# A change to a kernel

A Trainium2 kernel in Tile for eight cores. Each change is traced through the code before it is run; then its result is given, and at the end why.

## The inputs

From the reference program:

~~~python
D_MODEL = 1024
BATCH = 1
SEQ = 1024
DEPTH = 1
GRID_W = 64
CTX_LEN = 256
N_MIXERS = 2
S5_GROUP = 16
S5_GROUPS = D_MODEL // S5_GROUP
S5_STATE = 64
POOL_WINDOWS = (2, 4, 8, 16)
POOL_GROUPS = len(POOL_WINDOWS)
POOL_CH = D_MODEL // POOL_GROUPS
D_FF = 4 * D_MODEL
N_S5 = (DEPTH + N_MIXERS - 1) // N_MIXERS
N_POOL = DEPTH // N_MIXERS
DT_MIN = 1e-3
DT_MAX = 1e-1
EPS = 1e-6
kernel_name = "hybrid_s5_pool_prefix_dit"
_drawn_inputs = setup_float32
def setup_float32(seed: int = 0) -> dict:
    key = jax.random.key(0)
    ks = jax.random.split(key, 32)
    f = jnp.float32
    G, P, H, D = S5_GROUPS, S5_STATE, S5_GROUP, D_MODEL
    def nrm(k, shape, s):
        return jax.random.normal(k, shape, f) * s
    n_idx = jnp.arange(P, dtype=f)
    return {
        "x": nrm(ks[0], (BATCH, SEQ, D), 1.0),
        "c": nrm(ks[1], (BATCH, D), 1.0),
        "ctx": nrm(ks[2], (BATCH, CTX_LEN, D), 1.0),
        "c_ctx": nrm(ks[3], (D,), 1.0),
        "ada_w": nrm(ks[4], (DEPTH, D, 6 * D), 0.5 * D ** -0.5),
        "ada_b": nrm(ks[5], (DEPTH, 6 * D), 0.02),
        "norm1_g": 1.0 + nrm(ks[6], (DEPTH, D), 0.05),
        "norm2_g": 1.0 + nrm(ks[7], (DEPTH, D), 0.05),
        "s5_a_re": -0.5 + nrm(ks[8], (N_S5, 2, G, P), 0.02),
        "s5_a_im": math.pi * n_idx + nrm(ks[9], (N_S5, 2, G, P), 0.02),
        "s5_log_dt": jax.random.uniform(ks[10], (N_S5, 2, G), f,
                                         math.log(DT_MIN), math.log(DT_MAX)),
        "s5_b_re": nrm(ks[11], (N_S5, 2, G, P, H), H ** -0.5),
        "s5_b_im": nrm(ks[12], (N_S5, 2, G, P, H), H ** -0.5),
        "s5_c_re": nrm(ks[13], (N_S5, 2, G, H, P), P ** -0.5),
        "s5_c_im": nrm(ks[14], (N_S5, 2, G, H, P), P ** -0.5),
        "s5_d": nrm(ks[15], (N_S5, D), 1.0),
        "s5_glu_w": nrm(ks[16], (N_S5, D, D), D ** -0.5),
        "s5_glu_b": nrm(ks[17], (N_S5, D), 0.02),
        "pool_w": nrm(ks[18], (N_POOL, POOL_GROUPS, POOL_CH, POOL_CH), POOL_CH ** -0.5),
        "pool_scale": 1.0 + nrm(ks[19], (N_POOL, D), 0.05),
        "mlp_w1": nrm(ks[20], (DEPTH, D, D_FF), D ** -0.5),
        "mlp_b1": nrm(ks[21], (DEPTH, D_FF), 0.02),
        "mlp_w2": nrm(ks[22], (DEPTH, D_FF, D), D_FF ** -0.5),
        "mlp_b2": nrm(ks[23], (DEPTH, D), 0.02),
        "final_g": 1.0 + nrm(ks[24], (D,), 0.05),
    }
def setup_float32(seed=0):
    import zlib
    import numpy as np
    out = dict(_drawn_inputs(seed))
    spreads = {}
    factors = {'ctx': 8.0,
     'c_ctx': 8.0,
     'norm1_g': 8.0,
     's5_a_re': 8.0,
     's5_log_dt': 2.743,
     's5_b_re': 3.328,
     's5_b_im': 3.302,
     's5_c_re': 3.281,
     's5_c_im': 3.147,
     's5_glu_b': 8.0,
     'mlp_b1': 6.183,
     'mlp_b2': 8.0}
    for name, (base, spread) in spreads.items():
        noise = np.random.default_rng([zlib.crc32(name.encode()), seed]).standard_normal(out[name].shape)
        drawn = base * np.exp(spread * noise) if base else spread * noise
        out[name] = __import__('jax').numpy.asarray(drawn.astype(out[name].dtype))
    for name, factor in factors.items():
        out[name] = (out[name] * factor).astype(out[name].dtype)
    return out
def setup_inputs():
    return {k: jnp.asarray(v).astype(jnp.bfloat16) for k, v in setup_float32(0).items()}
~~~

## The kernel

This version passes the check below. Parts that the changes do not touch are left out, as marked.

~~~python
import math
import numpy as np
from concourse import mybir
import concourse.bass as bass
from concourse.libnrt import PhysicalAddress, get_dma_mask_from_physical, logical_to_physical_core_id
BF = mybir.dt.bfloat16
F32 = mybir.dt.float32
U32 = mybir.dt.uint32
I32 = mybir.dt.int32
AF = mybir.ActivationFunctionType
ALU = mybir.AluOpType
AX = mybir.AxisListType
ALL = ("core_a", "core_b", "hbm")
GROUPS = [list(range(8))]
TWO_PI = 6.2831845
RND = 12582912.0
def input_shard_spec():
    g = (None, None, ALL)
    return {
        "x": (None, None, ALL),
        "ctx": (None, None, ALL),
        "s5_a_re": g, "s5_a_im": g, "s5_log_dt": g,
        "s5_b_re": g, "s5_b_im": g, "s5_c_re": g, "s5_c_im": g,
        "s5_d": (None, ALL),
        "norm1_g": (None, ALL),
    }
def _consts():
    p = np.arange(128)
    ident = np.eye(128, dtype=np.float32)
    sel = (p[:, None] % 16 == p[None, :] % 16).astype(np.float32)
    mask = (p[:, None] // 16 == np.arange(8)[None, :]).astype(np.float32)
    expo = np.zeros((128, 16), np.float32)
    s8 = np.arange(8)
    expo[:64, :8], expo[64:, :8] = s8 + 1, 8 - s8
    expo[:64, 8:], expo[64:, 8:] = 7 - s8, s8
    q = np.broadcast_to(np.arange(160, dtype=np.float32), (128, 160))
    return np.ascontiguousarray(np.concatenate([ident, sel, mask, expo, q, np.full((128, 1), math.pi / 2, np.float32), np.full((128, 1), 1e-6, np.float32)], 1))
def kernel(tc, ins, outs):
    nc = tc.nc
    out = outs[0]
    V, S, P, T, Y = nc.vector, nc.scalar, nc.gpsimd, nc.tensor, nc.sync
    SYNC = mybir.DependencyInfo(mybir.DependencyClass.Sync, mybir.DependencyReason.DATA)
    NOSYNC = mybir.DependencyInfo(mybir.DependencyClass.NoSync, mybir.DependencyReason.DATA)
    paced = []
    pool_last = []
    def pch(ins):
        if pool_last:
            tc.add_manual_dep(ins.ins, pool_last[-1], NOSYNC, reason="pool order")
        pool_last.append(ins.ins.name)
        return ins
    def bulk(dst, src):
        d = Y.dma_start(out=dst, in_=src)
        if len(paced) >= 3:
            tc.add_manual_dep(d.ins, paced[-3], SYNC, reason="bulk loads stay short in the queue")
        if paced:
            tc.add_manual_dep(d.ins, paced[-1], NOSYNC, reason="bulk loads in order")
        paced.append(d.ins.name)
        return d
    with tc.sbuf_pool(name="sb", bufs=1) as sb, tc.psum_pool(name="ps", bufs=2) as psp:
        persist = {"cst", "wsrc",  "idb", "GLU", "W1", "fgb", "pc", "glub", "mo", "g1h", "sc2", "gb2", "mda", "md", "xres", "zr", "xT", "zT", "jnk"}
        s5 = tc.sbuf_pool(name="s5", bufs=1)
        cur = [s5.__enter__()]
        def st(name, shape, dt=F32, tag=None, bufs=None):
            kw = {} if bufs is None else {"bufs": bufs}
            return (sb if name in persist else cur[0]).tile(shape, dt, name=name, tag=tag or name, **kw)
        def pt(tag="big", dt=F32):
            n = 512 if dt == F32 else 1024
            return psp.tile([128, n], dt, name="ps_" + tag, tag=tag, bufs={"big": 7, "sm": 1}[tag])
        def warm(n, tag="sm", cols=512):
            wps = pt(tag)
            for _ in range(n):
                T.matmul(wps[:, 0:cols], lhsT=idb[:], rhs=wsrc[:, 0:cols], start=True, stop=True)
        cst_d = nc.inline_tensor(_consts(), name="cst")
        cst = st("cst", [128, 442])
        xch = st("xch", [128, 8, 128], BF)
        cch = st("cch", [128, 2, 128], BF)
        arow = st("arow", [16, 2, 64], BF)
        ldt = st("ldt", [8, 2], BF)
        brow = st("brow", [8, 2, 2, 1024], BF)
        crow = st("crow", [16, 128], BF)
        crw = st("crw", [128, 2, 2, 64], BF)
        S.dma_start(out=arow[0:8], in_=ins["s5_a_re"][0].rearrange("d g p -> g d p"))
        Y.dma_start(out=cst[:], in_=cst_d[:, :])
        S.dma_start(out=arow[8:16], in_=ins["s5_a_im"][0].rearrange("d g p -> g d p"))
        Y.dma_start(out=ldt[:], in_=ins["s5_log_dt"][0].rearrange("d g -> g d"))
        Y.dma_start(out=xch[:], in_=ins["x"][0].rearrange("(k s) c -> k s c", s=8))
        Y.dma_start(out=cch[:], in_=ins["ctx"][0].rearrange("(p j) c -> p j c", j=2))
        Y.dma_start(out=crow[0:8], in_=ins["c"][0].rearrange("(k p) -> k p", p=128))
        Y.dma_start(out=crow[8:16], in_=ins["c_ctx"].rearrange("(k p) -> k p", p=128))
        P.dma_start(out=brow[:, 0], in_=ins["s5_b_re"][0].rearrange("d g p h -> g d (p h)"))
        P.dma_start(out=brow[:, 1], in_=ins["s5_b_im"][0].rearrange("d g p h -> g d (p h)"))
        P.dma_start(out=crw[:, 0], in_=ins["s5_c_re"][0].rearrange("d g h p -> (g h) d p"))
        vrow = st("vrow", [4, 128], BF)
        P.dma_start(out=vrow[2:3, :], in_=ins["norm1_g"][:, :])
        P.dma_start(out=vrow[3:4, :], in_=ins["s5_d"][:, :])
        P.dma_start(out=crw[:, 1], in_=ins["s5_c_im"][0].rearrange("d g h p -> (g h) d p"))
        GLU = st("GLU", [128, 8, 1024], BF)
        def load_glu(i):
            bulk(GLU[:, 2 * i:2 * i + 2, :], ins["s5_glu_w"][0, 256 * i:256 * i + 256, :].rearrange("(k p) c -> p k c", p=128))
        load_glu(0)
        pid = Y.partition_id()
        ada1 = st("ada1", [128, 8, 2, 128], BF)
        def load_ada1(v):
            return Y.dma_start(
                out=ada1[:, :, v, :],
                in_=ins["ada_w"][0, :, bass.ds(pid * 128 + v * 1024, 128)].rearrange("(k p) c -> p k c", p=128))
        load_ada1(0)
        Y.dma_start(out=vrow[0:2, :], in_=ins["ada_b"][0, 0:2048].rearrange("(v c) -> v c", v=2)[:, bass.ds(pid * 128, 128)])
        ident = cst[:, 0:128]
        sel = cst[:, 128:256]
        mask = cst[:, 256:264]
        expo = cst[:, 264:280]
        qi = cst[:, 280:440]
        hpi = cst[:, 440:441]
        eps = cst[:, 441:442]
        lane = tc.manual_schedule(engines={mybir.EngineType.DVE, mybir.EngineType.Activation, mybir.EngineType.PE})
        lane.__enter__()
        jnk = st("jnk", [128, 512], BF)
        CP = st("CP", [128, 2, 8, 17, 16], BF)
        V.memset(jnk[:].bitcast(U32), 0)
        S.activation(out=jnk[:, 0:1], in_=jnk[:, 1:2], func=AF.Exp)
        idb = st("idb", [128, 128], BF)
        wsrc = st("wsrc", [128, 512], BF)
        V.memset(wsrc[:].bitcast(U32), 0)
        V.tensor_copy(idb[:], ident)
        ldx = st("ldx", [8, 2, 64], BF)
        V.tensor_copy(ldx[:], ldt[:].unsqueeze(2).to_broadcast([8, 2, 64]))
        idn = st("idn", [128, 128], BF)
        V.tensor_scalar(out=idn[:], in0=ident, scalar1=-1.0, scalar2=None, op0=ALU.mult)
        jb = st("jb", [128, 128], BF)
        V.tensor_copy(jb[:], ident[:, ::-1])
        aps = pt("sm")
        T.matmul(aps[:, 0:16], lhsT=arow[:].rearrange("g d p -> g (d p)"), rhs=idb[0:16, 0:16], start=True, stop=True)
        T.matmul(aps[:, 16:24], lhsT=ldx[:].rearrange("g d p -> g (d p)"), rhs=idb[0:8, 0:8], start=True, stop=True)
        dt_ = st("dt", [128, 8])
        S.activation(out=dt_[:], in_=aps[:, 16:24], func=AF.Exp)
        par = st("par", [128, 16])
        V.tensor_copy(par[:], aps[:, 0:16])
        are, aim = par[:, 0:8], par[:, 8:16]
        ssq = st("ssq", [128, 10])
        jnk2 = st("jnk2", [128, 8, 128], BF, "U")
        def sq(i, eng=V):
            src = xch[:, i, :] if i < 8 else cch[:, i - 8, :]
            if eng is S:
                S.activation(out=jnk[:, 128 * (i % 4):128 * (i % 4) + 128], in_=src, func=AF.Square, accum_out=ssq[:, i:i + 1])
            else:
                return V.scalar_tensor_tensor(out=jnk2[:, i % 8], in0=src, scalar=1.0, in1=src, op0=ALU.mult, op1=ALU.mult, accum_out=ssq[:, i:i + 1])
        den, t8 = st("den", [128, 8]), st("t8", [128, 8])
        dare, turn = st("dare", [128, 8]), st("turn", [128, 8])
        f8, r8 = st("f8", [128, 8]), st("r8", [128, 8])
        pwm = st("pwm", [128, 16, 8])
        AN = 128 + 8
        ang, rr, pabs = st("ang", [128, AN]), st("rr", [128, AN]), st("pabs", [128, AN])
        V.tensor_tensor(out=dare[:], in0=are, in1=dt_[:], op=ALU.mult)
        V.scalar_tensor_tensor(out=turn[:], in0=aim, scalar=1.0 / (2.0 * math.pi), in1=dt_[:], op0=ALU.mult, op1=ALU.mult)
        V.tensor_tensor(out=den[:], in0=are, in1=are, op=ALU.mult)
        V.tensor_scalar(out=f8[:], in0=turn[:], scalar1=8.0, scalar2=None, op0=ALU.mult)
        V.tensor_tensor(out=t8[:], in0=aim, in1=aim, op=ALU.mult)
        V.tensor_scalar(out=r8[:], in0=f8[:], scalar1=RND, scalar2=RND, op0=ALU.add, op1=ALU.subtract)
        V.tensor_tensor(out=pwm[:], in0=expo.unsqueeze(2).to_broadcast([128, 16, 8]), in1=dare[:].unsqueeze(1).to_broadcast([128, 16, 8]), op=ALU.mult)
        V.tensor_tensor(out=f8[:], in0=f8[:], in1=r8[:], op=ALU.subtract)
        V.tensor_tensor(out=ang[:, 0:128].rearrange("p (e g) -> p e g", g=8), in0=expo.unsqueeze(2).to_broadcast([128, 16, 8]),
                        in1=turn[:].unsqueeze(1).to_broadcast([128, 16, 8]), op=ALU.mult)
        V.tensor_scalar(out=ang[:, 128:136], in0=turn[:], scalar1=0.5, scalar2=None, op0=ALU.mult)
        sq(0)
        V.tensor_scalar(out=rr[:], in0=ang[:], scalar1=RND, scalar2=RND, op0=ALU.add, op1=ALU.subtract)
        sq(1)
        V.tensor_tensor(out=ang[:], in0=ang[:], in1=rr[:], op=ALU.subtract)
        sq(2)
        V.scalar_tensor_tensor(out=pabs[:], in0=ang[:], scalar=-1.0, in1=ang[:], op0=ALU.mult, op1=ALU.max)
        sq(3)
        sq(4)
        sq(5)
        ssql = sq(9)
        qa, qr = st("qa", [128, 8, 160]), st("qr", [128, 8, 160])
        pch(P.tensor_tensor(out=qa[:], in0=f8[:].unsqueeze(2).to_broadcast([128, 8, 160]), in1=qi.unsqueeze(1).to_broadcast([128, 8, 160]), op=ALU.mult))
        th = st("th", [128, 8])
        S.activation(out=th[:], in_=dare[:], func=AF.Tanh, scale=0.5)
        mag8 = st("mag8", [128, 8])
        S.activation(out=mag8[:], in_=dare[:], func=AF.Exp, scale=8.0)
        pmag = st("pmag", [128, 16, 8])
        S.activation(out=pmag[:], in_=pwm[:], func=AF.Exp)
        sq(6, S)
        aps2 = pt("sm")
        T.matmul(aps2[:, 0:16], lhsT=crow[:], rhs=idb[0:16, 0:16], start=True, stop=True)
        sq(7, S)
        sq(8, S)
        thc = st("thc", [128, 16])
        S.activation(out=thc[:], in_=aps2[:, 0:16], func=AF.Tanh, scale=0.5)
        S.activation(out=jnk[:, 0:1], in_=thc[:, 0:1], func=AF.Sin, scale=0.0)
        omt = st("omt", [128, 8])
        V.tensor_tensor(out=den[:], in0=den[:], in1=t8[:], op=ALU.add)
        V.tensor_scalar(out=omt[:], in0=th[:], scalar1=-0.5, scalar2=0.5, op0=ALU.mult, op1=ALU.add)
        V.reciprocal(out=den[:], in_=den[:])
        V.reciprocal(out=omt[:], in_=omt[:])
        em1 = st("em1", [128, 8])
        V.tensor_tensor(out=em1[:], in0=th[:], in1=omt[:], op=ALU.mult)
        ssqa = st("ssqa", [128, 8, 10])
        with tc.collective(replica_groups=GROUPS, shared_outs=[ssqa[:]], sems=1) as cc:
            (rv,) = cc.sems
            with tc.high_priority():
                inc = cc.remote_dma_broadcast_einops(ssqa[:], ssq[:], remote_sem=rv, repeat="R p f -> S p R f")
            strig = cc.last_trigger.ins.name
            cc.wait_inc(rv, inc, acquire=[ssqa[:]])
        bbp = st("bbp", [128, 2, 8, 48], BF)
        pch(P.memset(bbp[:].rearrange("p r g h -> p (r g h)").bitcast(U32), 0))
        MG = st("MG", [128, 8, 160])
        pch(P.tensor_copy(MG[:], mag8[:].unsqueeze(2).to_broadcast([128, 8, 160])))
        pch(P.memset(MG[:, :, 0:1], 0.0))
        a1 = load_ada1(1)
        tc.add_manual_dep(a1.ins, ssql.ins.name, SYNC, reason="sums of squares go first")
        paced.append(a1.ins.name)
        ada2 = st("ada2", [128, 8, 512], BF)
        def load_ada2(i):
            bulk(ada2[:, 4 * i:4 * i + 4], ins["ada_w"][0, 512 * i:512 * i + 512, bass.ds(pid * 512 + 2048, 512)].rearrange("(k p) c -> p k c", p=128))
        load_glu(1)
        load_ada2(0)
        load_ada2(1)
        load_glu(2)
        prow = st("prow", [96, 128], BF)
        for lo, hi, src in ((0, 8, ins["s5_glu_b"][0]), (8, 16, ins["mlp_b2"][0]), (16, 24, ins["norm2_g"][0]), (24, 56, ins["mlp_b1"][0]),
                            (56, 88, ins["ada_b"][0, 2048:6144]), (88, 96, ins["final_g"])):
            Y.dma_start(out=prow[lo:hi], in_=src.rearrange("(k p) -> k p", p=128))
        load_glu(3)
        W1 = st("W1", [128, 8, 4096], BF)
        for j in range(11):
            bulk(W1[:, :, 256 * j:256 * j + 256], ins["mlp_w1"][0, :, 256 * j:256 * j + 256].rearrange("(k p) c -> p k c", p=128))
        xT = st("xT", [128, 8, 128], BF)
        bcp = [pt(), pt()]
        bps = bcp[0]
        bv = bps[:, 0:256].rearrange("p (r g h) -> p r g h", r=2, g=8)
        for ri in range(2):
            for h in range(16):
                T.matmul(bv[:, ri, :, h], lhsT=brow[:, ri].rearrange("g d (p h) -> g d p h", h=16)[:, :, :, h], rhs=idb[0:8, 0:8], start=True, stop=True)
        cps = bcp[1]
        for ri in range(2):
            T.matmul(cps[:, ri * 128:ri * 128 + 128], lhsT=crw[:, ri].rearrange("q d p -> q (d p)"), rhs=idb[:], start=True, stop=True)
        cfh = st("cfh", [128, 16])
        V.tensor_scalar(out=cfh[:], in0=aps2[:, 0:16], scalar1=0.5, scalar2=None, op0=ALU.mult)
        sil = st("sil", [128, 8, 2], BF)
        V.scalar_tensor_tensor(out=sil[:].rearrange("p k v -> p v k"), in0=thc[:].rearrange("p (v k) -> p v k", v=2), scalar=1.0,
                               in1=cfh[:].rearrange("p (v k) -> p v k", v=2), op0=ALU.add, op1=ALU.mult)
        warm(8, "big")
        mps = pt("sm")
        T.matmul(mps[:, 8:12], lhsT=vrow[:], rhs=idb[0:4, 0:4], start=True, stop=True)
        for v in range(2):
            for k in range(8):
                T.matmul(mps[:, 2 * v:2 * v + 2], lhsT=ada1[:, k, v, :], rhs=sil[:, k, :], start=(k == 0), stop=(k == 7))
        psin, pcos = st("psin", [128, AN]), st("pcos", [128, AN])
        S.activation(out=psin[:], in_=ang[:], func=AF.Sin, scale=TWO_PI)
        S.activation(out=pcos[:], in_=pabs[:], func=AF.Sin, scale=-TWO_PI, bias=hpi)
        pre, pim = st("pre", [128, 16, 8]), st("pim", [128, 16, 8])
        V.tensor_tensor(out=pim[:], in0=pmag[:], in1=psin[:, 0:128].rearrange("p (e g) -> p e g", g=8), op=ALU.mult)
        V.tensor_tensor(out=pre[:], in0=pmag[:], in1=pcos[:, 0:128].rearrange("p (e g) -> p e g", g=8), op=ALU.mult)
        V.tensor_scalar(out=qr[:], in0=qa[:], scalar1=RND, scalar2=RND, op0=ALU.add, op1=ALU.subtract)
        pch(P.tensor_tensor(out=qa[:], in0=qr[:], in1=qa[:], op=ALU.subtract))
        pch(P.memset(CP[:].rearrange("p r g e h -> p (r g e h)").bitcast(U32), 0))
        csb = st("csb", [128, 2, 8, 16], BF)
        csn = st("csn", [128, 2, 8, 16], BF)
        PX = {}
        def expand(nm, eng):
            lo = 8 if nm[0] == "W" else 0
            t = pre if nm[1] == "r" else pim
            PX[nm] = st("PX" + nm, [128, 8, 8, 16], BF)
            src = t[:, lo:lo + 8, :].rearrange("p e g -> p g e").unsqueeze(3).to_broadcast([128, 8, 8, 16])
            if eng is S:
                S.copy(PX[nm][:], src)
            else:
                eng.tensor_copy(PX[nm][:], src)
        expand("Wi", S)
        expand("Wr", S)
        expand("Cr", S)
        expand("Ci", S)
        S.activation(out=qr[:], in_=qa[:], func=AF.Abs)
        def spread(ap):
            return ap.unsqueeze(2).to_broadcast([128, 8, 8, 16])
        nre, nim = st("nre", [128, 8]), st("nim", [128, 8])
        kre, kim = st("kre", [128, 8]), st("kim", [128, 8])
        ssum, rstd = st("ssum", [128, 10]), st("rstd", [128, 10])
        hx, ya = st("hx", [128, 10]), st("ya", [128, 10])
        t8b = st("t8b", [128, 8])
        tb = st("tb", [128, 2, 2, 8, 16])
        bb = bbp[:, :, :, 16:32]
        def spread16(ap):
            return ap.unsqueeze(2).to_broadcast([128, 8, 16])
        vcol, mcol = st("vcol", [128, 4]), st("mcol", [128, 5])
        V.tensor_copy(nim[0:64, :], pim[0:64, 0, :])
        V.tensor_copy(nim[64:128, :], pim[64:128, 7, :])
        V.tensor_tensor(out=nre[0:64, :], in0=em1[0:64, :], in1=pcos[0:64, 0:8], op=ALU.mult)
        V.tensor_tensor(out=nre[64:128, :], in0=em1[64:128, :], in1=pcos[64:128, 56:64], op=ALU.mult)
        V.tensor_tensor(out=t8[:], in0=psin[:, 128:136], in1=psin[:, 128:136], op=ALU.mult)
        V.tensor_tensor(out=nim[:], in0=nim[:], in1=den[:], op=ALU.mult)
        V.scalar_tensor_tensor(out=nre[:], in0=t8[:], scalar=-2.0, in1=nre[:], op0=ALU.mult, op1=ALU.add)
        V.tensor_copy(csb[:].rearrange("p r g h -> p (r g h)"), cps[:, 0:256])
        V.tensor_tensor(out=nre[:], in0=nre[:], in1=den[:], op=ALU.mult)
        V.tensor_reduce(out=ssum[:], in_=ssqa[:].rearrange("p r f -> p f r"), axis=AX.X, op=ALU.add)
        V.tensor_tensor(out=kre[:], in0=nre[:], in1=are, op=ALU.mult)
        V.tensor_tensor(out=t8[:], in0=nim[:], in1=aim, op=ALU.mult)
        V.tensor_scalar(out=ssum[:], in0=ssum[:], scalar1=1.0 / 1024.0, scalar2=1e-6, op0=ALU.mult, op1=ALU.add)
        V.tensor_tensor(out=kim[:], in0=nim[:], in1=are, op=ALU.mult)
        V.tensor_tensor(out=t8b[:], in0=nre[:], in1=aim, op=ALU.mult)
        V.tensor_scalar(out=ya[:].bitcast(I32), in0=ssum[:].bitcast(I32), scalar1=1, scalar2=None, op0=ALU.logical_shift_right)
        V.tensor_tensor(out=kre[:], in0=kre[:], in1=t8[:], op=ALU.add)
        V.tensor_scalar(out=hx[:], in0=ssum[:], scalar1=-0.5, scalar2=None, op0=ALU.mult)
        V.tensor_scalar(out=rstd[:].bitcast(I32), in0=ya[:].bitcast(I32), scalar1=-1, scalar2=0x5F3759DF, op0=ALU.mult, op1=ALU.add)
        V.tensor_tensor(out=kim[:], in0=kim[:], in1=t8b[:], op=ALU.subtract)
        V.tensor_tensor(out=ya[:], in0=rstd[:], in1=rstd[:], op=ALU.mult)
        V.tensor_tensor(out=tb[:, 0, 0], in0=bv[:, 0], in1=spread16(kre[:]), op=ALU.mult)
        V.tensor_tensor(out=ya[:], in0=ya[:], in1=hx[:], op=ALU.mult)
        V.tensor_tensor(out=tb[:, 0, 1], in0=bv[:, 1], in1=spread16(kre[:]), op=ALU.mult)
        V.scalar_tensor_tensor(out=rstd[:], in0=ya[:], scalar=1.5, in1=rstd[:], op0=ALU.add, op1=ALU.mult)
        V.tensor_tensor(out=tb[:, 1, 0], in0=bv[:, 0], in1=spread16(kim[:]), op=ALU.mult)
        V.tensor_tensor(out=ya[:], in0=rstd[:], in1=rstd[:], op=ALU.mult)
        V.tensor_tensor(out=tb[:, 1, 1], in0=bv[:, 1], in1=spread16(kim[:]), op=ALU.mult)
        V.tensor_tensor(out=ya[:], in0=ya[:], in1=hx[:], op=ALU.mult)
        V.tensor_tensor(out=bb[:, 1], in0=tb[:, 0, 1], in1=tb[:, 1, 0], op=ALU.add)
        V.scalar_tensor_tensor(out=rstd[:], in0=ya[:], scalar=1.5, in1=rstd[:], op0=ALU.add, op1=ALU.mult)
        V.tensor_tensor(out=bb[:, 0], in0=tb[:, 0, 0], in1=tb[:, 1, 1], op=ALU.subtract)
        V.tensor_tensor(out=ya[:], in0=rstd[:], in1=rstd[:], op=ALU.mult)
        V.tensor_tensor(out=ya[:], in0=ya[:], in1=hx[:], op=ALU.mult)
        V.tensor_copy(vcol[:], mps[:, 8:12])
        V.scalar_tensor_tensor(out=rstd[:], in0=ya[:], scalar=1.5, in1=rstd[:], op0=ALU.add, op1=ALU.mult)
        V.tensor_scalar(out=mcol[:, 0:2], in0=mps[:, 2:4], scalar1=vcol[:, 1:2], scalar2=1.0, op0=ALU.add, op1=ALU.add)
        V.tensor_scalar(out=mcol[:, 2:4], in0=mps[:, 0:2], scalar1=vcol[:, 0:1], scalar2=None, op0=ALU.add)
        V.tensor_copy(mcol[:, 4:5], vcol[:, 3:4])
        V.tensor_scalar(out=mcol[:, 0:2], in0=mcol[:, 0:2], scalar1=vcol[:, 2:3], scalar2=None, op0=ALU.mult)
        ct = [st("ct%d" % i, [128, 8, 8, 16], BF) for i in range(2)]
        pch(P.tensor_scalar(out=csn[:], in0=csb[:], scalar1=-1.0, scalar2=None, op0=ALU.mult))
        pch(P.tensor_copy(CP[:, 0, :, 8, :], csb[:, 0]))
        pch(P.tensor_copy(CP[:, 1, :, 8, :], csn[:, 1]))
        pch(P.tensor_tensor(out=ct[0][:], in0=spread(csb[:, 0]), in1=PX["Cr"][:], op=ALU.mult))
        pch(P.tensor_tensor(out=PX["Cr"][:], in0=spread(csn[:, 1]), in1=PX["Cr"][:], op=ALU.mult))
        pch(P.tensor_tensor(out=ct[1][:], in0=spread(csb[:, 1]), in1=PX["Ci"][:], op=ALU.mult))
        mm = st("mm", [128, 5, 8])
        V.tensor_tensor(out=mm[:], in0=mask.unsqueeze(1).to_broadcast([128, 5, 8]), in1=mcol[:].unsqueeze(2).to_broadcast([128, 5, 8]), op=ALU.mult)
        warm(7, "big")
        xps = pt("sm")
        T.matmul(xps[:, 0:40], lhsT=sel, rhs=mm[:].rearrange("p v g -> p (v g)"), start=True, stop=True)
        warm(7, "big")
        mex = st("mex", [128, 5, 8])
        WP = [st("WP%d" % w, [128, 8, 8, 16], BF) for w in range(2)] + [None, None]
        xs, cs = st("xs", [128, 8, 8, 16], BF), st("cs", [128, 8, 2, 16], BF)
        def norm(i, eng=V):
            src, dst = xch[:, i, :].rearrange("p (g h) -> p g h", h=16), xs[:, :, i, :]
            if eng is V:
                V.tensor_scalar(out=dst, in0=src, scalar1=rstd[:, i:i + 1], scalar2=None, op0=ALU.mult)
            else:
                S.activation(out=dst, in_=src, func=AF.Identity, scale=rstd[:, i:i + 1])
        for i in (1, 2, 4, 5, 7):
            norm(i, S)
        V.tensor_tensor(out=WP[1][:], in0=spread(bb[:, 1]), in1=PX["Wi"][:], op=ALU.mult)
        norm(0)
        WP[2] = PX["Wi"]
        V.tensor_tensor(out=WP[2][:], in0=spread(bb[:, 0]), in1=PX["Wi"][:], op=ALU.mult)
        V.tensor_copy(mex[:].rearrange("p v g -> p (v g)"), xps[:, 0:40])
        norm(3)
        norm(6)
        V.tensor_tensor(out=WP[0][:], in0=spread(bb[:, 0]), in1=PX["Wr"][:], op=ALU.mult)
        for j in range(2):
            V.tensor_scalar(out=cs[:, :, j, :], in0=cch[:, j, :].rearrange("p (g h) -> p g h", h=16), scalar1=rstd[:, 8 + j:9 + j], scalar2=None, op0=ALU.mult)
        U = st("U", [128, 8, 192], BF)
        ups = [pt("big", BF) for _ in range(2)]
        for g in range(8):
            T.transpose(ups[g % 2][:, 64 * (g - g % 2):64 * (g - g % 2) + 128], xs[:, g].rearrange("p s h -> p (s h)"), idb[:])
        cps2 = pt("sm")
        cv = cps2[:, 0:256].rearrange("p (g k) -> p g k", g=8)
        for g in range(8):
            for q in range(4):
                T.matmul(cv[32 * q:32 * q + 32, g, :], lhsT=cs[:, g].rearrange("p j h -> p (j h)"), rhs=idb[:, q::4], start=True, stop=True)
        ctmp = st("ctmp", [128, 8, 32])
        WP[3] = PX["Wr"]
        V.tensor_tensor(out=WP[3][:], in0=spread(bb[:, 1]), in1=PX["Wr"][:], op=ALU.mult)
        V.tensor_tensor(out=ctmp[:], in0=cv, in1=mex[:, 1, :].unsqueeze(2).to_broadcast([128, 8, 32]), op=ALU.mult)
        QC, QQ = st("QC", [128, 8, 160], BF), st("QQ", [128, 2, 8, 160], BF)
        S.activation(out=QC[:], in_=qr[:], func=AF.Sin, scale=-TWO_PI, bias=hpi)
        for g in range(1, 8, 2):
            S.activation(out=U[:, g, 32:160], in_=ups[1][:, 64 * g - 64:64 * g + 64], func=AF.Identity, scale=mex[:, 0, g:g + 1], bias=mex[:, 2, g:g + 1])
        S.activation(out=QQ[:, 1], in_=qa[:], func=AF.Sin, scale=-TWO_PI)
        WT = st("WT", [128, 8, 2, 128], BF)
        for g2 in range(4):
            wps = pt()
            for gi in range(2):
                g = 2 * g2 + gi
                for ri in range(2):
                    o = wps[:, (gi * 2 + ri) * 128:(gi * 2 + ri) * 128 + 128]
                    T.matmul(o, lhsT=WP[2 * ri][:, g].rearrange("p s h -> p (s h)"), rhs=idb[:], start=True, stop=False)
                    T.matmul(o, lhsT=WP[2 * ri + 1][:, g].rearrange("p s h -> p (s h)"), rhs=(idn if ri == 0 else idb)[:], start=False, stop=True)
            S.copy(WT[:, 2 * g2:2 * g2 + 2].rearrange("p g r d -> p (g r d)"), wps[:])
        V.tensor_tensor(out=U[:, :, 0:32], in0=ctmp[:], in1=mex[:, 3, :].unsqueeze(2).to_broadcast([128, 8, 32]), op=ALU.add)
        for g in range(0, 8, 2):
            V.tensor_scalar(out=U[:, g, 32:160], in0=ups[0][:, 64 * g:64 * g + 128], scalar1=mex[:, 0, g:g + 1], scalar2=mex[:, 2, g:g + 1], op0=ALU.mult, op1=ALU.add)
            if g == 0:
                V.tensor_copy(U[:, :, 160:192], U[:, :, 0:32])
        CL = st("CL", [128, 2, 8, 8, 16], BF)
        V.tensor_tensor(out=CL[:, 1], in0=spread(csn[:, 0]), in1=PX["Ci"][:], op=ALU.mult)
        def pad(ri, d, eng):
            hs, lo = (slice(0, 64), 9) if d == 0 else (slice(64, 128), 0)
            i = eng(out=CP[hs, ri, :, lo:lo + 8, :], in_=CL[hs, ri])
            if eng == P.tensor_copy:
                pch(i)
        Dg = st("Dg", [128, 8, 32], BF)
        pch(P.tensor_tensor(out=Dg[:], in0=ident[:, 0:32].unsqueeze(1).to_broadcast([128, 8, 32]), in1=mex[:, 4, :].unsqueeze(2).to_broadcast([128, 8, 32]), op=ALU.mult))
        mps2 = pt("sm")
        for b in range(4):
            for k in range(8):
                T.matmul(mps2[:, b:b + 1], lhsT=ada2[:, k, 128 * b:128 * b + 128], rhs=sil[:, k, 0:1], start=(k == 0), stop=(k == 7))
        VS = st("VS", [128, 2, 8, 160], BF, "qr")
        for g in range(8):
            vp = pt()
            for ri in range(2):
                T.matmul(vp[0:64, 160 * ri:160 * ri + 160], lhsT=WT[:, g, ri, 0:64], rhs=U[:, g, 0:160], start=True, stop=True)
                T.matmul(vp[64:128, 160 * ri:160 * ri + 160], lhsT=WT[:, g, ri, 64:128], rhs=U[:, g, 191:31:-1], start=True, stop=True)
            S.copy(VS[:, :, g, :], vp[:, 0:320].rearrange("p (r q) -> p r q", r=2))
        MT = st("MT", [128, 8, 128], BF)
        kp = pt()
        def strips():
            for gi in range(2):
                for ri in range(2):
                    for o in range(2):
                        for c in range(4):
                            g = 2 * c + gi
                            T.matmul(kp[32 * c:32 * c + 32, 224 * gi:224 * gi + 224], lhsT=bbp[:, ri, g, 16 - 16 * o:48 - 16 * o],
                                     rhs=CP[:, ri, g, 2 - o:16 - o].rearrange("p e h -> p (e h)"), start=(gi + ri + o == 0), stop=False, skip_group_check=True)
                for c in range(4):
                    T.matmul(kp[32 * c:32 * c + 32, 224 * gi + 96:224 * gi + 128], lhsT=idb[:, 0:32], rhs=Dg[:, 2 * c + gi], start=False, stop=(gi == 1), skip_group_check=True)
        def strip(c):
            for j in range(4):
                S.copy(MT[32 * j:32 * j + 32, 2 * c:2 * c + 2], kp[32 * c:32 * c + 32, 0:448].rearrange("p (g e) -> p g e", g=2)[:, :, 16 * (6 - 2 * j):16 * (6 - 2 * j) + 128])
        HH = st("HH", [128, 4, 2, 2, 160], BF)
        HP = st("HP", [128, 4, 8, 128], BF, "brow")
        dps, dpx = {}, {}
        def demod(b):
            gs = slice(2 * b, 2 * b + 2)
            dp = dpx[b] = st("dp", [128, 4, 2, 160], BF, bufs=2)
            def two(lo, v, q, eng):
                d = eng.tensor_tensor(out=dp[:, lo:lo + 2], in0=v, in1=q.unsqueeze(1).to_broadcast([128, 2, 2, 160]), op=ALU.mult)
                if eng is P:
                    pch(d)
            two(2, VS[:, ::-1, gs], QQ[:, 1, gs], P if b > 1 else V)
            two(0, VS[:, :, gs], QC[:, gs], P if b > 2 else V)
        def demod2(b):
            dp = dpx[b]
            dm = [pt(), pt()]
            for ri in range(2):
                T.matmul(dm[ri][:, 0:320], lhsT=idb[:], rhs=dp[:, ri].rearrange("p g q -> p (g q)"), start=True, stop=False)
                T.matmul(dm[ri][:, 0:320], lhsT=(idb, idn)[ri][:], rhs=dp[:, 2 + ri].rearrange("p g q -> p (g q)"), start=False, stop=True)
            dps[b] = dm
        def scan(b):
            gs = slice(2 * b, 2 * b + 2)
            for ri in range(2):
                V.tensor_tensor_scan(out=HH[:, b, ri].rearrange("p g q -> p (g q)"), data0=MG[:, gs].rearrange("p g q -> p (g q)"),
                                     data1=dps[b][ri][:, 0:320], initial=0.0, op0=ALU.mult, op1=ALU.add)
        def remod(b):
            gs = slice(2 * b, 2 * b + 2)
            hh = HH[:, b, :, :, 31:159]
            V.tensor_tensor(out=HP[:, 0:2, gs], in0=hh, in1=QC[:, gs, 31:159].unsqueeze(1).to_broadcast([128, 2, 2, 128]), op=ALU.mult)
            if b == 0:
                V.tensor_tensor(out=HP[:, 2:4, gs], in0=hh[:, ::-1], in1=QQ[:, :, gs, 31:159], op=ALU.mult)
            elif b < 3:
                pch(P.tensor_tensor(out=HP[:, 2:4, gs], in0=hh[:, ::-1], in1=QQ[:, :, gs, 31:159], op=ALU.mult))
            else:
                pch(P.tensor_tensor(out=HP[:, 3, gs], in0=hh[:, 0], in1=QQ[:, 1, gs, 31:159], op=ALU.mult))
                V.tensor_tensor(out=HP[:, 2, gs], in0=hh[:, 1], in1=QQ[:, 0, gs, 31:159], op=ALU.mult)
        z = st("z", [128, 8, 8, 16], BF, "PXWr")
        yb = st("yb", [128, 4, 256], BF, "PXWi")
        tabs = (0, 1, 0, 1)
        cols = [slice(128 * gi, 128 * gi + 128) for gi in range(2)]
        def backward(b):
            yq = pt()
            for gi in range(2):
                for j in range(4):
                    T.matmul(yq[:, cols[gi]], lhsT=HP[:, j, 2 * b + gi, :], rhs=CP[:, tabs[j], 2 * b + gi, 0:8].rearrange("p e h -> p (e h)"), start=(j == 0), stop=(j == 3))
            S.copy(yb[:, b], yq[:, 0:256])
        def forward(b):
            yp = pt()
            for gi in range(2):
                T.matmul(yp[:, cols[gi]], lhsT=U[:, 2 * b + gi, 32:160], rhs=MT[:, 2 * b + gi, :], start=(gi == 0), stop=False, skip_group_check=True)
            for gi in range(2):
                for j in range(4):
                    T.matmul(yp[:, cols[gi]], lhsT=HP[:, j, 2 * b + gi, :], rhs=CP[:, tabs[j], 2 * b + gi, 9:17].rearrange("p e h -> p (e h)"), start=False, stop=False, skip_group_check=True)
            return yp
        def gelu(b, yp):
            T.matmul(yp[:, 0:256], lhsT=jb[:], rhs=yb[:, b], start=False, stop=True, skip_group_check=True)
            S.activation(out=z[:, :, 2 * b:2 * b + 2, :].rearrange("p t g h -> p g t h"), in_=yp[:, 0:256].rearrange("p (g t h) -> p g t h", g=2, t=8), func=AF.Gelu_apprx_tanh)
        V.tensor_tensor(out=CL[:, 1], in0=CL[:, 1], in1=PX["Cr"][:], op=ALU.add)
# ... lines 486 to 489 left out
        V.tensor_tensor(out=CL[:, 0], in0=ct[0][:], in1=ct[1][:], op=ALU.subtract)
# ... lines 491 to 540 left out
        V.tensor_scalar(out=glub[:], in0=pc[:, 0:8], scalar1=0.5, scalar2=None, op0=ALU.mult)
        b1c = pc[:, 24:56]
        mo = st("mo", [128, 32])
        V.tensor_tensor(out=mo[:], in0=mda[:].rearrange("p r f -> p (r f)"), in1=pc[:, 56:88], op=ALU.add)
        g1h, sc2, gb2 = st("g1h", [128, 8]), st("sc2", [128, 8]), st("gb2", [128, 8])
        V.tensor_scalar(out=g1h[:], in0=mo[:, 0:8], scalar1=0.5, scalar2=None, op0=ALU.mult)
        sh2 = mo[:, 8:16]
        V.scalar_tensor_tensor(out=sc2[:], in0=mo[:, 16:24], scalar=1.0, in1=pc[:, 16:24], op0=ALU.add, op1=ALU.mult)
        fgc = pc[:, 88:96]
        g2c = mo[:, 24:32]
        V.tensor_tensor(out=gb2[:], in0=g2c, in1=pc[:, 8:16], op=ALU.mult)
# ... lines 552 to 569 left out
        for j in range(11, 16):
            for k in range(2 if j == 11 else 1):
                ks = (slice(2, 8) if k else slice(0, 2)) if j == 11 else slice(0, 8)
                d = bulk(W1[:, ks, 256 * j:256 * j + 256], ins["mlp_w1"][0, :, 256 * j:256 * j + 256].rearrange("(k p) c -> p k c", p=128)[:, ks])
                if j == 11 and k == 1:
                    tc.add_manual_dep(d.ins, zlast.ins.name, SYNC, reason="z goes first")
# ... lines 576 to 589 left out
        sqs = {}
        def sums(co):
            T.matmul(sp[:, 0:128], lhsT=ones[:], rhs=sqs[co], start=(co == 0), stop=(co == 7), skip_group_check=True)
        xn = st("xn", [128, 8, 130], BF)
# ... lines 594 to 596 left out
        def square1(co, eng=P):
            sqs[co] = sqa[:, co]
            d = eng.tensor_tensor(out=sqs[co], in0=x1[:, co, :], in1=x1[:, co, :], op=ALU.mult)
            if eng is P:
                pch(d)
        def resid(co):
            V.scalar_tensor_tensor(out=x1[:, co, :], in0=ygs[co][:], scalar=g1h[:, co:co + 1], in1=xres[:, co, :], op0=ALU.mult, op1=ALU.add)
            square1(co)
        def scaled(co, eng=S):
            if eng is S:
                S.activation(out=xn[:, co, 0:128], in_=x1[:, co, :], func=AF.Identity, scale=sc2[:, co:co + 1])
            else:
                V.tensor_scalar(out=xn[:, co, 0:128], in0=x1[:, co, :], scalar1=sc2[:, co:co + 1], scalar2=None, op0=ALU.mult)
        zg, zx, zgs, zxs = (wsrc[:, 128 * i:128 * i + 128] for i in range(4))
        V.tensor_scalar(out=zg, in0=zr[:, 7, :], scalar1=g1h[:, 7:8], scalar2=None, op0=ALU.mult)
        V.scalar_tensor_tensor(out=zx, in0=zr[:, 7, :], scalar=g1h[:, 7:8], in1=xres[:, 7, :], op0=ALU.mult, op1=ALU.add)
        V.tensor_scalar(out=zgs, in0=zg, scalar1=sc2[:, 7:8], scalar2=None, op0=ALU.mult)
        V.tensor_scalar(out=zxs, in0=zx, scalar1=sc2[:, 7:8], scalar2=None, op0=ALU.mult)
# ... lines 615 to 633 left out
        V.tensor_tensor(out=ygs[7][:], in0=tgs[7][:], in1=zgs, op=ALU.mult)
        scaled(6, V)
        V.tensor_tensor(out=xn[:, 7, 0:128], in0=ygs[7][:], in1=zxs, op=ALU.add)
        S.activation(out=jnk[:, 0:1], in_=tgs[7][:, 0:1], func=AF.Sqrt, scale=0.0, bias=eps)
        V.tensor_tensor(out=zg, in0=tgs[7][:], in1=zg, op=ALU.mult)
        V.tensor_tensor(out=x1[:, 7, :], in0=zg, in1=zx, op=ALU.add)
        square1(7, V)
        fgd = st("fgd", [128, 8, 128], BF)
        x1b = st("x1b", [128, 8, 128])
        pch(P.tensor_tensor(out=x1b[:], in0=x1[:], in1=gb2[:].unsqueeze(2).to_broadcast([128, 8, 128]), op=ALU.add))
        NT = (80, 48)
        pch(P.tensor_tensor(out=fgd[:], in0=ident.unsqueeze(1).to_broadcast([128, 8, 128]), in1=fgc.unsqueeze(2).to_broadcast([128, 8, 128]), op=ALU.mult))
        oa = [sb.tile([128, 8, 1024], BF, name="oa0", tag="GLU")[0:NT[0], 0:7, 0:512], None] + [st("oa%d" % i, [NT[1], 7, 512], BF)[:] for i in (2, 3)]
        for t in oa:
            if t is not None:
                pch(P.memset(t.bitcast(U32), 0))
        ms2, rs2 = st("ms2", [128, 128]), st("rs2", [128, 128])
        h = st("h", [128, 32, 128], BF)
        hrs = {}
        def square(fb):
            f0, n = 3 * fb, min(3, 32 - 3 * fb)
            V.tensor_tensor(out=h[:, f0:f0 + n], in0=hrs[fb][:, 0:n], in1=hrs[fb][:, 0:n], op=ALU.mult)
        for fb in range(11):
# ... lines 657 to 663 left out
            if fb == 0:
                for co in range(8):
                    sums(co)
                S.activation(out=ms2[:], in_=sp[:, 0:128], func=AF.Sqrt, scale=1.0 / 1024.0, bias=eps)
                V.reciprocal(out=rs2[:], in_=ms2[:])
# ... lines 669 to 680 left out
        oa[1] = sb.tile([128, 8, 4096], BF, name="oa1", tag="W1")[0:NT[0], 0:7, 0:512]
        pch(P.memset(oa[1].bitcast(U32), 0))
        os_, x2s, sqf = [], [], []
        for i, n in enumerate(NT):
# ... lines 685 to 687 left out
        def residual(i, co, src):
            lo, n = (0, 80)[i], NT[i]
            V.scalar_tensor_tensor(out=x2s[i][:, co], in0=src, scalar=g2c[:, co:co + 1], in1=x1b[:, co, lo:lo + n], op0=ALU.mult, op1=ALU.add)
            S.activation(out=sqf[i][:, co], in_=x2s[i][:, co], func=AF.Square)
        turned = {}
        def turn(i, cos):
            n = NT[i]
            if i not in turned:
                turned[i] = ([pt(), pt()], pt("sm"))
            tp, sp2 = turned[i]
            for co in cos:
                T.matmul(tp[co // 4][0:n, 128 * (co % 4):128 * (co % 4) + 128], lhsT=x2s[i][:, co], rhs=fgd[:, co], start=True, stop=True)
                T.matmul(sp2[0:n, 0:1], lhsT=sqf[i][:, co], rhs=ones[:, 0:1], start=(co == 0), stop=(co == 7))
        def normalise(i):
            n = NT[i]
            tp, sp2 = turned[i]
            sst, rsf = st("sst%d" % i, [n, 1]), st("rsf%d" % i, [n, 1])
            S.activation(out=sst[:], in_=sp2[0:n, 0:1], func=AF.Sqrt, scale=1.0 / 1024.0, bias=eps[0:n])
            V.reciprocal(out=rsf[:], in_=sst[:])
            S.activation(out=os_[i][:, 0:512], in_=tp[0][0:n, 0:512], func=AF.Identity, scale=rsf[:, 0:1])
            V.tensor_scalar(out=os_[i][:, 512:1024], in0=tp[1][0:n, 0:512], scalar1=rsf[:, 0:1], scalar2=None, op0=ALU.mult)
        ov = out[0].rearrange("(k r) c -> k r c", r=8)
        def deliver():
# ... lines 711 to 715 left out
                    def phys(c):
                        return logical_to_physical_core_id(base + c, arm.node_id_4, trn_type="TRN2")
# ... lines 718 to 728 left out
            with tc.If(pid == 0):
                last = None
                for q, (i, c0, c1) in enumerate(parts):
# ... lines 732 to 735 left out
                    for d in ds:
                        if last:
                            tc.add_manual_dep(d.ins, last, NOSYNC, reason="in the order of arrival")
                        last = d.ins.name
        mp, bp = [pt(), pt()], [pt() for _ in range(4)]
        EARLY = 8
        def second(co, f):
            lo = 48 * (co // 4)
            T.matmul(bp[co % 4][:, lo:lo + 48], lhsT=W2[f // 2][:, f % 2, 128 * co:128 * co + 128], rhs=h[:, f, 80:128],
                     start=(f == 0 and co < 4), stop=(f == 31 and co > 3), skip_group_check=True)
# ... lines 746 to 772 left out
~~~

## The check

Each version is built for the chip and then run in the instruction-level simulator with its race detector on. The run must end, and the outputs must be finite and agree with the reference within bounds. A version can fail by a data race, a semaphore race, a deadlock, NaN or inf, wrong values, a read of memory that it has not written, or a refusal by the build. The simulator fills memory that was never written with NaN and refuses most reads of bytes that still belong to an earlier tile. Tile gives a tile its slot at its first write; tiles of one tag take their slots in the order in which the code first writes them, while other ready work may be reordered; a deadlock over slots is found when the kernel is built. The race detector takes semaphore waits and drains, with what follows from them, as order. Queue order serves between TensorE's matmuls and transposes, except in the row-tile case below; on another engine it does not order a compute instruction's write after an earlier compute instruction's read, whatever the distance. It also counts as data races, when nothing orders them, two engines on one PSUM bank and 32-partition quadrant, reads included; two matmuls from different row tiles of one tiling mode into one bank and quadrant; and two Pool instructions in which different Q7 cores both read or both write the same 16 partitions, the cores being counted from each operand's start partition. A wait on an engine's compute instruction covers its earlier compute instructions. Most reads of SBUF or PSUM bytes last written under another tensor's name are refused, padding included.

## Change 1, to the kernel above

~~~diff
--- before.py
+++ after.py
@@ -117,11 +117,14 @@
         lane.__enter__()
         jnk = st("jnk", [128, 512], BF)
         CP = st("CP", [128, 2, 8, 17, 16], BF)
+        bbp = st("bbp", [128, 2, 8, 48], BF)
         V.memset(jnk[:].bitcast(U32), 0)
         S.activation(out=jnk[:, 0:1], in_=jnk[:, 1:2], func=AF.Exp)
         idb = st("idb", [128, 128], BF)
         wsrc = st("wsrc", [128, 512], BF)
         V.memset(wsrc[:].bitcast(U32), 0)
+        V.memset(CP[:].rearrange("p r g e h -> p (r g e h)").bitcast(U32), 0)
+        V.memset(bbp[:].rearrange("p r g h -> p (r g h)").bitcast(U32), 0)
         V.tensor_copy(idb[:], ident)
         ldx = st("ldx", [8, 2, 64], BF)
         V.tensor_copy(ldx[:], ldt[:].unsqueeze(2).to_broadcast([8, 2, 64]))
@@ -169,9 +172,9 @@
         sq(2)
         V.scalar_tensor_tensor(out=pabs[:], in0=ang[:], scalar=-1.0, in1=ang[:], op0=ALU.mult, op1=ALU.max)
         sq(3)
-        sq(4)
+        sq4 = sq(4)
         sq(5)
-        ssql = sq(9)
+        sq(9)
         qa, qr = st("qa", [128, 8, 160]), st("qr", [128, 8, 160])
         pch(P.tensor_tensor(out=qa[:], in0=f8[:].unsqueeze(2).to_broadcast([128, 8, 160]), in1=qi.unsqueeze(1).to_broadcast([128, 8, 160]), op=ALU.mult))
         th = st("th", [128, 8])
@@ -202,13 +205,11 @@
                 inc = cc.remote_dma_broadcast_einops(ssqa[:], ssq[:], remote_sem=rv, repeat="R p f -> S p R f")
             strig = cc.last_trigger.ins.name
             cc.wait_inc(rv, inc, acquire=[ssqa[:]])
-        bbp = st("bbp", [128, 2, 8, 48], BF)
-        pch(P.memset(bbp[:].rearrange("p r g h -> p (r g h)").bitcast(U32), 0))
         MG = st("MG", [128, 8, 160])
         pch(P.tensor_copy(MG[:], mag8[:].unsqueeze(2).to_broadcast([128, 8, 160])))
         pch(P.memset(MG[:, :, 0:1], 0.0))
         a1 = load_ada1(1)
-        tc.add_manual_dep(a1.ins, ssql.ins.name, SYNC, reason="sums of squares go first")
+        tc.add_manual_dep(a1.ins, sq4.ins.name, SYNC, reason="sums of squares go first")
         paced.append(a1.ins.name)
         ada2 = st("ada2", [128, 8, 512], BF)
         def load_ada2(i):
@@ -254,7 +255,6 @@
         V.tensor_tensor(out=pre[:], in0=pmag[:], in1=pcos[:, 0:128].rearrange("p (e g) -> p e g", g=8), op=ALU.mult)
         V.tensor_scalar(out=qr[:], in0=qa[:], scalar1=RND, scalar2=RND, op0=ALU.add, op1=ALU.subtract)
         pch(P.tensor_tensor(out=qa[:], in0=qr[:], in1=qa[:], op=ALU.subtract))
-        pch(P.memset(CP[:].rearrange("p r g e h -> p (r g e h)").bitcast(U32), 0))
         csb = st("csb", [128, 2, 8, 16], BF)
         csn = st("csn", [128, 2, 8, 16], BF)
         PX = {}
@@ -277,7 +277,6 @@
         nre, nim = st("nre", [128, 8]), st("nim", [128, 8])
         kre, kim = st("kre", [128, 8]), st("kim", [128, 8])
         ssum, rstd = st("ssum", [128, 10]), st("rstd", [128, 10])
-        hx, ya = st("hx", [128, 10]), st("ya", [128, 10])
         t8b = st("t8b", [128, 8])
         tb = st("tb", [128, 2, 2, 8, 16])
         bb = bbp[:, :, :, 16:32]
@@ -299,27 +298,16 @@
         V.tensor_scalar(out=ssum[:], in0=ssum[:], scalar1=1.0 / 1024.0, scalar2=1e-6, op0=ALU.mult, op1=ALU.add)
         V.tensor_tensor(out=kim[:], in0=nim[:], in1=are, op=ALU.mult)
         V.tensor_tensor(out=t8b[:], in0=nre[:], in1=aim, op=ALU.mult)
-        V.tensor_scalar(out=ya[:].bitcast(I32), in0=ssum[:].bitcast(I32), scalar1=1, scalar2=None, op0=ALU.logical_shift_right)
         V.tensor_tensor(out=kre[:], in0=kre[:], in1=t8[:], op=ALU.add)
-        V.tensor_scalar(out=hx[:], in0=ssum[:], scalar1=-0.5, scalar2=None, op0=ALU.mult)
-        V.tensor_scalar(out=rstd[:].bitcast(I32), in0=ya[:].bitcast(I32), scalar1=-1, scalar2=0x5F3759DF, op0=ALU.mult, op1=ALU.add)
+        pch(P.tensor_scalar(out=rstd[:], in0=ssum[:], scalar1=-0.5, scalar2=None, op0=ALU.pow))
         V.tensor_tensor(out=kim[:], in0=kim[:], in1=t8b[:], op=ALU.subtract)
-        V.tensor_tensor(out=ya[:], in0=rstd[:], in1=rstd[:], op=ALU.mult)
         V.tensor_tensor(out=tb[:, 0, 0], in0=bv[:, 0], in1=spread16(kre[:]), op=ALU.mult)
-        V.tensor_tensor(out=ya[:], in0=ya[:], in1=hx[:], op=ALU.mult)
         V.tensor_tensor(out=tb[:, 0, 1], in0=bv[:, 1], in1=spread16(kre[:]), op=ALU.mult)
-        V.scalar_tensor_tensor(out=rstd[:], in0=ya[:], scalar=1.5, in1=rstd[:], op0=ALU.add, op1=ALU.mult)
         V.tensor_tensor(out=tb[:, 1, 0], in0=bv[:, 0], in1=spread16(kim[:]), op=ALU.mult)
-        V.tensor_tensor(out=ya[:], in0=rstd[:], in1=rstd[:], op=ALU.mult)
         V.tensor_tensor(out=tb[:, 1, 1], in0=bv[:, 1], in1=spread16(kim[:]), op=ALU.mult)
-        V.tensor_tensor(out=ya[:], in0=ya[:], in1=hx[:], op=ALU.mult)
         V.tensor_tensor(out=bb[:, 1], in0=tb[:, 0, 1], in1=tb[:, 1, 0], op=ALU.add)
-        V.scalar_tensor_tensor(out=rstd[:], in0=ya[:], scalar=1.5, in1=rstd[:], op0=ALU.add, op1=ALU.mult)
         V.tensor_tensor(out=bb[:, 0], in0=tb[:, 0, 0], in1=tb[:, 1, 1], op=ALU.subtract)
-        V.tensor_tensor(out=ya[:], in0=rstd[:], in1=rstd[:], op=ALU.mult)
-        V.tensor_tensor(out=ya[:], in0=ya[:], in1=hx[:], op=ALU.mult)
         V.tensor_copy(vcol[:], mps[:, 8:12])
-        V.scalar_tensor_tensor(out=rstd[:], in0=ya[:], scalar=1.5, in1=rstd[:], op0=ALU.add, op1=ALU.mult)
         V.tensor_scalar(out=mcol[:, 0:2], in0=mps[:, 2:4], scalar1=vcol[:, 1:2], scalar2=1.0, op0=ALU.add, op1=ALU.add)
         V.tensor_scalar(out=mcol[:, 2:4], in0=mps[:, 0:2], scalar1=vcol[:, 0:1], scalar2=None, op0=ALU.add)
         V.tensor_copy(mcol[:, 4:5], vcol[:, 3:4])
~~~

### Trace

1. The hunks, in diff order:
 - `bbp` [128,2,8,48] BF is created earlier, beside `CP`. Its tag is its own name, in the s5 pool.
 - `V.memset` of `CP` (2·8·17·16 = 4352 BF, 2176 U32 words) and of `bbp` (768 BF, 384 words) are added on DVE after the `wsrc` memset.
 - The result of `sq(4)` is kept as `sq4`; `sq(9)` no longer keeps its result.
 - The Pool creation and memset of `bbp` are removed. The SYNC edge of `a1` goes to `sq4` instead of `ssql`.
 - The Pool memset of `CP` is removed.
 - Tiles `hx` and `ya` are removed.
 - Three Newton rounds and the integer seed on DVE are replaced by one Pool `tensor_scalar` with `ALU.pow`, from `ssum` to `rstd`, [128,10] F32.

2. Are the two new memsets well formed? Both views are contiguous and have an even BF count, so the U32 bitcast divides evenly: 4352/2 = 2176 and 768/2 = 384. The value is 0 and the destination is SBUF. The Trainium skill's VectorE page describes issuing a zero memset of 2-byte data as uint32 when the pattern is whole words at a 4-byte start. `wsrc` and `jnk` take the same form a few lines above. The operands are legal.

3. Does every reader of `bbp` still find written bytes? `strips` reads `bbp[:, ri, g, 16 - 16 * o:48 - 16 * o]`. For o=0 this is columns 16:48 and for o=1 it is 0:32, so the pads 0:16 and 32:48 are needed along with the middle. The memset covers 0:48 for every ri and g, under the name `bbp`. The middle 16:32 is then overwritten through `bb` by the two DVE ops that write `bb[:, 1]` and `bb[:, 0]`.
 The memset and these writes are now on one engine, with the memset many instructions earlier in the DVE lane, and the tile dependency (write after write) is tracked by access history. PE's read depends on both DVE writers. Closed by the full-range memset.

4. Does every reader of `CP` find written bytes and in the right order? `strips` reads e from 2−o to 15−o, `backward` reads 0:8, `forward` reads 9:17. The writers after the memset are `CP[:, 0, :, 8, :]` and `CP[:, 1, :, 8, :]` on Pool, and `pad`, which fills 9:17 on partitions 0:64 and 0:8 on 64:128. The unfilled halves must be zero.
 Formerly Pool cleared `CP` and Pool's own copies followed. Now DVE clears and Pool copies, so the order is a cross-engine write-after-write edge; the two accesses overlap in one tile, so a semaphore wait is generated. The zero comes much earlier than any copy in trace order, so no copy can be wiped out by it. The pad calls are in lines left out; whichever engine they use, they write the same tile after the memset in program order.

5. Does moving the first write of `CP` and `bbp` earlier disturb slots? Both tags appear once in the printed lines, with one buffer each in the s5 pool, and no printed tile is created with tag `"CP"` or `"bbp"`. An earlier first write waits on no predecessor. The tags that are shared (such as `"U"`, `"qr"`, `"brow"`, `"PXWr"`, `"PXWi"`) keep their order. Space only falls, by `hx` and `ya`.

6. Does the changed edge for `a1` lose an ordering that protects data? `load_ada1(1)` writes `ada1[:, :, 1, :]`, a fresh half that only the `mps` matmuls read; those wait for the DMA by their data. The old edge was stated to let the sums of squares go first, which is a matter of timing. `sq(4)` uses the default `eng=V`, so it takes the returning branch and `sq4.ins.name` exists; `sq(9)` also wrote through V and its value is simply dropped. No printed line uses `ssql` later. `paced.append(a1.ins.name)` stays, so `load_glu(1)` still follows `a1`. The broadcast of `ssq` depends on all ten columns, including `sq(6..8, S)`, through the tile, not through `a1`.

7. Is the pow operand legal on Pool? Input and output are SBUF F32 tiles, [128,10], unit step, starting at partition 0; no PSUM is touched, which is the prohibition for GpSimd in the Trainium skill's PSUM page. The Trainium skill does not say which ALU operations Pool's `tensor_scalar` accepts. `op1` is absent and `scalar2=None`, a form Pool already uses for `csn`. Nothing printed refuses it; `pow` stays the least certain element of the diff.

8. Is the value right? `ssum` is the sum of squares over 1024 plus 1e-6, positive, so (ssum)^−0.5 is finite. The Newton form it replaces had `hx = -0.5*ssum` and `rstd*(1.5 + hx*rstd²)`, which converges to the same ssum^−0.5. All ten columns are produced in one instruction. With x of unit spread and ctx at eight, values near 1 and 64 give about 1 and 0.125.

9. Who reads and writes around `rstd`? Former writers were DVE; now Pool alone writes once. Readers: `norm(i, S)` uses `scale=rstd[:, i:i + 1]`, `norm(0)`, `norm(3)`, `norm(6)` on DVE, and `cs` on DVE. Each is a read after a Pool write in one tile, giving a wait. `ssum` is written twice on DVE, the last being the scale and add; Pool waits on that. Nothing writes `ssum` or `rstd` again in the printed lines, so no write follows an earlier read unguarded. No printed line uses the names `ya` and `hx` any longer, and the omitted ranges cannot be checked.

10. Could the Pool chain deadlock? Its order is now: `qa` product, `MG` copy, `MG` column memset, `qa` subtraction, pow, `csn`, the two `CP` copies, `ct[0]`, and so on. The pow needs `ssum`, which needs `ssqa` from the collective and the DVE lane up to that line. DVE up to there needs `qa` (before pow), Act's `psin`/`pcos`, and PE's `cps`; none needs `csn` or anything Pool does after pow. After the pow, DVE first needs Pool again at the norms. ACT's expansions precede its norms, and ACT's Abs needs only the `qa` subtraction. No cycle appears. The collective's trigger is traced before the pow and depends on nothing later on Pool.

11. Do neighbouring Pool instructions clash between cores? The pow starts at partition 0 over 128 partitions, as do the `qa` subtraction and `csn`, so each core meets its own 16 partitions, and the three touch different tiles. The shared DVE port only delays an instruction.

12. Weighing: coverage, order, slots and values all closed. The riskiest new access is the Pool write of `rstd`, closed by tile-tracked reads in `norm` and by the chain order; the legality of `pow` on Pool is the remaining doubt. The forecast is that the version passes.

Verdict before the run: it passes the check (chance of passing: 82 in 100).

### Result

The version was refused by the build.

~~~text
AssertionError: tensor_scalar on nc.gpsimd: op0=pow and op1=bypass must each be one of bypass, add, subtract, mult, max, min, is_equal, is_gt, is_ge, is_le, is_lt, the Pool engine's TENSOR_SCALAR op set (neuron-cc: NCC_IXCG966 "Instruction engine check failed (Pool)"; a bit-vector op pair is a Vector-engine-only form there, NCC_IBIR766). not_equal and the bit-vector ops run on nc.vector.tensor_scalar; divide, pow, mod and abs_max on neither engine's tensor_scalar
~~~

## Trying a fix

The message refuses `tensor_scalar` on `nc.gpsimd` with `op0=pow` and `op1=bypass`. The one printed line of that form is the added `pch(P.tensor_scalar(out=rstd[:], in0=ssum[:], ..., op0=ALU.pow))`; `bypass` is its absent second operation and is allowed, `pow` is not. Step 7 left this as a doubt. Moving the line to DVE is no cure, as the message rules out `pow` on either engine. A repair has to form ssum^-0.5 from accepted operations. The removed seed needs a logical shift, a Vector-only form, so its two operations return to DVE. The halving and three Newton rounds need only `mult` and `add`, so they stay on Pool, keeping the arithmetic off the DVE lane. The other printed Pool `tensor_scalar`, for `csn`, uses `mult`.

~~~diff
--- before.py
+++ after.py
@@ -300,5 +300,13 @@
         V.tensor_tensor(out=t8b[:], in0=nre[:], in1=aim, op=ALU.mult)
         V.tensor_tensor(out=kre[:], in0=kre[:], in1=t8[:], op=ALU.add)
-        pch(P.tensor_scalar(out=rstd[:], in0=ssum[:], scalar1=-0.5, scalar2=None, op0=ALU.pow))
+        hx, ya = st("hx", [128, 10]), st("ya", [128, 10])
+        V.tensor_scalar(out=ya[:].bitcast(I32), in0=ssum[:].bitcast(I32), scalar1=1, scalar2=None, op0=ALU.logical_shift_right)
+        V.tensor_scalar(out=rstd[:].bitcast(I32), in0=ya[:].bitcast(I32), scalar1=-1, scalar2=0x5F3759DF, op0=ALU.mult, op1=ALU.add)
+        pch(P.tensor_scalar(out=hx[:], in0=ssum[:], scalar1=-0.5, scalar2=None, op0=ALU.mult))
+        for _ in range(3):
+            pch(P.tensor_tensor(out=ya[:], in0=rstd[:], in1=rstd[:], op=ALU.mult))
+            pch(P.tensor_tensor(out=ya[:], in0=ya[:], in1=hx[:], op=ALU.mult))
+            pch(P.tensor_scalar(out=ya[:], in0=ya[:], scalar1=1.5, scalar2=None, op0=ALU.add))
+            pch(P.tensor_tensor(out=rstd[:], in0=ya[:], in1=rstd[:], op=ALU.mult))
         V.tensor_tensor(out=kim[:], in0=kim[:], in1=t8b[:], op=ALU.subtract)
         V.tensor_tensor(out=tb[:, 0, 0], in0=bv[:, 0], in1=spread16(kre[:]), op=ALU.mult)
~~~

Each new Pool operation is `mult` or `add` on SBUF F32 tiles from partition 0, so the refusal should go. The seed and the three rounds repeat the arithmetic of the passing version. `hx` and `ya` take back the space they had there. The new risk is the crossing from DVE to Pool on `ya` and `rstd`, which tile tracking orders; DVE needs nothing from these rounds before its norms. A fault hidden behind the build refusal remains possible but unlikely. Chance of passing: 88 in 100.

The patched version passed the check.

The patched version passed the check but was not run on a chip. The run confirms that the build accepts the 13 Pool operations that replace the `pow`, and that the outputs stay within bounds. This run isolates neither the early memsets nor the edge to `sq4`. The patch cures the fault. It gives up the single instruction, puts the two seed operations back on DVE and takes back the scratch space of `hx` and `ya`; ten of the twelve removed DVE operations stay off DVE.

## Why change 1 failed

An engine's `tensor_scalar` accepts only its own operation set, whatever the shapes, dtypes and memory, and for Pool the build asserts this as the instruction is made. The message lists Pool's set, and pow is not in it. Before the change no printed line used `pow`: the inverse root was formed from a shift, mult and add, all on DVE.

On a chip. The build refuses this version, so no program exists and nothing reaches a chip.

The trace in hindsight. Step 7 went wrong. It closed on "Nothing printed refuses it", which is the absence of a rule, and on the `scalar2=None` form used for `csn`. That use has `op0=ALU.mult`, so it supports the form, not pow. The printed code held a hint, no proof: Pool's other arithmetic shown uses mult, add and subtract only, and the old code spent a bit-trick seed and three Newton rounds on `V` where one `pow` instruction, had it been accepted, would have done. Step 12 named this doubt and still forecast a pass.

Step 10's conclusion of no cycle could not be tested by the refused build. The patched version, with more Pool instructions at that point of the chain, ran to its end. Steps 2 to 6 concern parts that the patched version keeps, except the space that step 5 counts as saved by dropping `hx` and `ya`, which the patch brings back.

To carry over. When a change puts an ALU operation on an engine that no printed line uses it on, check that operation against that engine's accepted set; a familiar call form with another op0 proves nothing, and pow is in neither engine's `tensor_scalar`.
